# A change to a kernel

A Trainium2 kernel in Tile. Each change is traced through the code before it is run; then its result is given, and at the end why.

## The inputs

From the reference program:

~~~python
D_MODEL = 1024
BATCH = 1
SEQ = 512
DEPTH = 2
GRID_W = 64
CTX_LEN = 256
N_MIXERS = 2
NA_HEADS = 16
NA_HEAD_DIM = D_MODEL // NA_HEADS
NA_KH_MAX = 8
NA_KW = 16
NA_KB = 2 * NA_KW
NA_NCB = GRID_W // NA_KW
SG_CHUNK = 128
SG_HALF = 3 * D_MODEL
SG_GROUP_CH = 128
SG_GROUPS = SG_HALF // SG_GROUP_CH
MLP_HIDDEN = 4 * D_MODEL
N_ATTN_LAYERS = (DEPTH + N_MIXERS - 1) // N_MIXERS
N_SG_LAYERS = DEPTH // N_MIXERS
EPS = 1e-6
NEG_INF = -1e30
kernel_name = "hybrid_natten_gmlp_dit_prefix"
_drawn_inputs = setup_inputs
def setup_inputs(seed: int = 0) -> dict:
    key = jax.random.key(seed)
    ks = jax.random.split(key, 24)
    f32 = jnp.float32
    nrm = lambda k, shape, s: jax.random.normal(k, shape, f32) * s
    D = D_MODEL
    return {
        "x": nrm(ks[0], (BATCH, SEQ, D), 1.0),
        "c": nrm(ks[1], (BATCH, D), 1.0),
        "ctx": nrm(ks[2], (BATCH, CTX_LEN, D), 1.0),
        "c_ctx": nrm(ks[3], (D,), 1.0),
        "ada_w": nrm(ks[4], (DEPTH, D, 6 * D), 0.5 * D ** -0.5),
        "ada_b": nrm(ks[5], (DEPTH, 6 * D), 0.02),
        "norm1_g": 1.0 + nrm(ks[6], (DEPTH, D), 0.02),
        "norm2_g": 1.0 + nrm(ks[7], (DEPTH, D), 0.02),
        "mlp_w1": nrm(ks[8], (DEPTH, D, MLP_HIDDEN), D ** -0.5),
        "mlp_w2": nrm(ks[9], (DEPTH, MLP_HIDDEN, D), MLP_HIDDEN ** -0.5),
        "na_w_qkv": nrm(ks[10], (N_ATTN_LAYERS, D, 3 * D), D ** -0.5),
        "na_q_norm": 1.0 + nrm(ks[11], (N_ATTN_LAYERS, NA_HEAD_DIM), 0.02),
        "na_k_norm": 1.0 + nrm(ks[12], (N_ATTN_LAYERS, NA_HEAD_DIM), 0.02),
        "na_rpb": nrm(ks[13], (N_ATTN_LAYERS, NA_HEADS, 2 * NA_KH_MAX - 1, 2 * NA_KW - 1), 0.02),
        "na_w_o": nrm(ks[14], (N_ATTN_LAYERS, D, D), D ** -0.5),
        "sg_w_in": nrm(ks[15], (N_SG_LAYERS, D, 2 * SG_HALF), D ** -0.5),
        "sg_b_in": nrm(ks[16], (N_SG_LAYERS, 2 * SG_HALF), 0.02),
        "sg_ln_g": 1.0 + nrm(ks[17], (N_SG_LAYERS, SG_HALF), 0.02),
        "sg_ln_b": nrm(ks[18], (N_SG_LAYERS, SG_HALF), 0.02),
        "sg_w_s": nrm(ks[19], (N_SG_LAYERS, SG_GROUPS, SG_CHUNK, SG_CHUNK), SG_CHUNK ** -0.5),
        "sg_b_s": 1.0 + nrm(ks[20], (N_SG_LAYERS, SG_GROUPS, SG_CHUNK), 0.02),
        "sg_w_o": nrm(ks[21], (N_SG_LAYERS, SG_HALF, D), SG_HALF ** -0.5),
    }
def setup_inputs(seed=0):
    import zlib
    import numpy as np
    out = dict(_drawn_inputs(seed))
    spreads = {}
    factors = {'norm1_g': 8.0,
     'norm2_g': 4.423,
     'na_q_norm': 8.0,
     'na_k_norm': 8.0,
     'na_rpb': 26.619,
     'sg_b_in': 8.0,
     'sg_ln_g': 32.915,
     'sg_ln_b': 35.32,
     'sg_b_s': 34.1}
    for name, (base, spread) in spreads.items():
        noise = np.random.default_rng([zlib.crc32(name.encode()), seed]).standard_normal(out[name].shape)
        drawn = base * np.exp(spread * noise) if base else spread * noise
        out[name] = __import__('jax').numpy.asarray(drawn.astype(out[name].dtype))
    for name, factor in factors.items():
        out[name] = (out[name] * factor).astype(out[name].dtype)
    return out
~~~

## The kernel

This version passes the check below.

~~~python
from contextlib import ExitStack
import numpy as np
import concourse.bass as bass
import concourse.tile as tile
from concourse import mybir
from concourse.masks import make_identity
from concourse._compat import with_exitstack
F32 = mybir.dt.float32
F32R = mybir.dt.float32r
AF = mybir.ActivationFunctionType
ALU = mybir.AluOpType
AX = mybir.AxisListType
PSUM = bass.MemoryType.PSUM
P = 128
D = 1024
KC = D // P
T = 512
TC = 256
NPAIR = 8
HID = 4096
SGH = 3072
NG = 24
EPS = 1e-6
UNIT = 1536
KOFF = (0, 1, 3, 4)
COL_N1 = (0, 16)
COL_N2 = (8, 24)
COL_ADAB = 32
COL_BINU = 128
COL_CC = 152
NCOLS = 168
SECTIONS = [("qkv", NPAIR * KC, 384), ("o", KC * NPAIR, P),
            ("1a0", 128, P), ("2a0", 128, P), ("1a1", 128, P), ("2a1", 128, P),
            ("v", 6 * KC, 512),
            ("u0", 48, P), ("s0", 48, P), ("u1", 48, P), ("s1", 48, P),
            ("u2", 48, P), ("s2", 48, P), ("u3", 48, P), ("s3", 48, P),
            ("1b0", 128, P), ("2b0", 128, P), ("1b1", 128, P), ("2b1", 128, P)]
COLUMNS = sum(n * w for _, n, w in SECTIONS)
class Weights:
    def __init__(self, nc, raw_pool, pool, wall, ahead=2):
        self.nc, self.raw_pool, self.pool, self.ahead, self.wall = nc, raw_pool, pool, ahead, wall
        self.first, self.width = {}, {}
        c = 0
        for key, n, w in SECTIONS:
            self.first[key], self.width[key] = c, w
            c += n * w
        self.tiles = {}
        self.raw = {}
        self.loaded = self.done = 0
        self.more, self.parts = None, 4
    def load(self, unit, note=lambda i: None):
        while self.loaded <= min(unit, self.wall.shape[0] - 1):
            raw = self.raw_pool.tile([P, UNIT], F32, tag="raw", bufs=2, name="raw")
            note(self.nc.sync.dma_start(out=raw, in_=self.wall[self.loaded]))
            self.raw[self.loaded] = raw
            self.loaded += 1
    def casts(self, act, vec):
        self.load(self.done)
        raw = self.raw.pop(self.done)
        pool = self.more if self.more is not None and self.done % 4 == 3 else self.pool
        hi = pool.tile([P, UNIT], F32R, tag="whi", name="whi")
        lo = pool.tile([P, UNIT], F32R, tag="wlo", name="wlo")
        self.tiles[self.done] = (hi, lo)
        self.done += 1
        def part(c):
            cs = slice(c, c + UNIT // self.parts)
            act.copy(out=hi[:, cs], in_=raw[:, cs])
            vec.tensor_tensor(out=lo[:, cs], in0=raw[:, cs], in1=hi[:, cs], op=ALU.subtract)
        return [lambda c=c: part(c) for c in range(0, UNIT, UNIT // self.parts)]
    def upto(self, unit):
        while self.done <= min(unit, self.wall.shape[0] - 1):
            for part in self.casts(self.nc.scalar, self.nc.vector):
                part()
    def get(self, key, i):
        w = self.width[key]
        u, c = divmod(self.first[key] + i * w, UNIT)
        assert c + w <= UNIT
        self.upto(u + self.ahead - 1)
        hi, lo = self.tiles[u]
        return hi[:, c:c + w], lo[:, c:c + w]
@with_exitstack
def backbone_kernel(ctx: ExitStack, tc: tile.TileContext, x0T, xT, cols, ada0, ada1, qknorm, bias_t,
                    wall, wsT, bs, binv, lngb, out):
    nc = tc.nc
    vec, act, pe, pool = nc.vector, nc.scalar, nc.tensor, nc.gpsimd
    const = ctx.enter_context(tc.tile_pool(name="const", bufs=1))
    raw_pool = ctx.enter_context(tc.tile_pool(name="rawp", bufs=2))
    hp = ctx.enter_context(tc.tile_pool(name="hp", bufs=1))
    ps = ctx.enter_context(tc.tile_pool(name="ps", bufs=1, space=PSUM))
    def bank(tag, bufs):
        return ps.tile([P, 512], F32, tag=tag, bufs=bufs, name="ps_" + tag)
    def mm():
        return bank("mm", 3)
    W = Weights(nc, raw_pool, ctx.enter_context(tc.tile_pool(name="wa", bufs=3)), wall)
    ident = const.tile([P, P], F32, name="ident")
    make_identity(nc, ident)
    ones = const.tile([P, P], F32, name="ones")
    vec.memset(ones, 1.0)
    eps = const.tile([P, 1], F32, name="eps")
    vec.memset(eps, EPS)
    col = const.tile([P, NCOLS], F32, name="col")
    mod = const.tile([P, 96], F32, name="mod")
    modc = const.tile([P, 16], F32, name="modc")
    A1 = [const.tile([P, KC], F32, name=f"A1_{l}") for l in range(2)]
    A2 = [const.tile([P, KC], F32, name=f"A2_{l}") for l in range(2)]
    A1c = const.tile([P, KC], F32, name="A1c")
    def mcol(l, v, kc):
        i = (l * 6 + v) * KC + kc
        return mod[:, i:i + 1]
    def mvec(l, v):
        i = (l * 6 + v) * KC
        return mod[:, i:i + KC]
    h_hi = [hp.tile([P, T], F32R, tag=f"hh{k}", name=f"hh{k}") for k in range(KC)]
    h_lo = [hp.tile([P, T], F32R, tag=f"hl{k}", name=f"hl{k}") for k in range(KC)]
    class Norm:
        def __init__(self, sp):
            self.sp = sp
            self.acc = sp.tile([P, T], F32, tag="acc", name="acc")
        def add(self, k, xk, c0, c1, eng):
            a = self.acc[:, c0:c1]
            if k == 0:
                act.activation(out=a, in_=xk[:, c0:c1], func=AF.Square)
            else:
                sq = self.sp.tile([P, c1 - c0], F32, tag=f"sq{c1 - c0}", name="sq")
                act.activation(out=sq, in_=xk[:, c0:c1], func=AF.Square)
                eng.tensor_tensor(out=a, in0=a, in1=sq, op=ALU.add)
        def finish(self, c0, c1):
            w = c1 - c0
            sps = bank("s", 2)
            pe.matmul(sps[:, :w], lhsT=ones, rhs=self.acc[:, c0:c1], start=True, stop=True)
            r = self.sp.tile([P, T], F32, tag="rstd", name="rstd")[:, c0:c1]
            act.activation(out=r, in_=sps[:, :w], func=AF.Sqrt, scale=1.0 / D, bias=eps)
            vec.reciprocal(out=r, in_=r)
            return r
    def modulated(sp, x, r, c0, c1, A, shift, hi, lo):
        for k in range(KC):
            t = sp.tile([P, T // 2], F32, tag="nt", bufs=3, name="nt")
            xk, hk, lk = x[k][:, c0:c1], hi[k][:, c0:c1], lo[k][:, c0:c1]
            if k % 3 == 1:
                pool.tensor_tensor(out=t, in0=xk, in1=r, op=ALU.mult)
                act.activation(out=t, in_=t, func=AF.Identity, scale=A[:, k:k + 1], bias=shift(k))
                act.copy(out=hk, in_=t)
                vec.tensor_tensor(out=lk, in0=t, in1=hk, op=ALU.subtract)
            else:
                vec.scalar_tensor_tensor(out=t, in0=xk, scalar=A[:, k:k + 1], in1=r, op0=ALU.mult, op1=ALU.mult)
                act.activation(out=hk, in_=t, func=AF.Identity, bias=shift(k))
                vec.scalar_tensor_tensor(out=lk, in0=t, scalar=shift(k), in1=hk, op0=ALU.add, op1=ALU.subtract)
    in_order = tc.keep_in_program_order
    class InOrder:
        def __init__(self, engine):
            self.engine = engine
        def __getattr__(self, name):
            f = getattr(self.engine, name)
            return lambda *a, **k: in_order(f(*a, **k))
    HALVES = ((0, T // 2), (T // 2, T))
    def products(o, terms, start, stop, shared=False, eng=pe):
        n = len(terms) * 3
        i = 0
        for (ah, al), (bh, bl) in terms:
            for a, b in ((ah, bh), (ah, bl), (al, bh)):
                eng.matmul(o, lhsT=a, rhs=b, start=start and i == 0, stop=stop and i == n - 1,
                           skip_group_check=shared)
                i += 1
    def qkv_products(o, t, w, k, begin=True, shared=False, eng=pe):
        if t < 4:
            s = slice(t * P, (t + 1) * P)
            products(o[:, :384], [((h_hi[k][:, s], h_lo[k][:, s]), w)], begin and k == 0, k == KC - 1,
                     eng=eng)
        else:
            s = slice((t - 4) * P, (t - 3) * P)
            products(o[:, :256], [((hc_hi[k][:, s], hc_lo[k][:, s]), (w[0][:, P:], w[1][:, P:]))],
                     begin and k == 0, k == KC - 1, shared, eng)
    act.dma_start(out=col, in_=cols)
    cb_pool = ExitStack()
    cbp = cb_pool.enter_context(tc.tile_pool(name="cbp", bufs=1, side="right"))
    cb = cbp.tile([P, D], F32, name="cb")
    gain = const.tile([P, 2, 64], F32, name="gain")
    kgain = const.tile([P, 64], F32, name="kgain")
    hc_stack = ExitStack()
    hcp = hc_stack.enter_context(tc.tile_pool(name="hcp", bufs=1))
    hc_hi = [hcp.tile([P, TC], F32R, name=f"hch{k}") for k in range(KC)]
    hc_lo = [hcp.tile([P, TC], F32R, name=f"hcl{k}") for k in range(KC)]
    def gains(o, scale, n0):
        vec.scalar_tensor_tensor(out=o, in0=scale, scalar=1.0, in1=col[:, n0:n0 + KC],
                                 op0=ALU.add, op1=ALU.mult)
    pre_stack = ExitStack()
    pre = pre_stack.enter_context(tc.tile_pool(name="pre", bufs=1))
    cc = pre.tile([P, KC, 32], F32, name="cc")
    vec.memset(cc, 0.0)
    act.activation(out=cc[:, :, :2], in_=col[:, COL_CC:COL_CC + 16].rearrange("p (k i) -> p k i", i=2), func=AF.Silu)
    o0 = [mm(), mm(), mm(), bank("o", 1)]
    oc = bank("t", 2)
    o0 += [oc[:, :256], oc[:, 256:]]
    with pre_stack:
        x0l = pre.tile([P, KC, T], F32, name="x0l")
        x0c = pre.tile([P, KC, TC], F32, name="x0c")
        rl = pre.tile([P, T], F32, name="rl")
        rc = pre.tile([P, TC], F32, name="rc")
        junk = pre.tile([P, 1], F32, name="junk")
        x0 = [x0l[:, :, :TC], x0l[:, :, TC:], x0c]
        pe_, vec_, act_ = InOrder(pe), InOrder(vec), InOrder(act)
        def squares(i):
            sq = pre.tile([P, KC, TC], F32, tag="psq", bufs=2, name="psq")
            for ks in (slice(0, KC // 2), slice(KC // 2, KC)):
                act_.activation(out=sq[:, ks], in_=x0[i][:, ks], func=AF.Square)
            return sq
        def fold(sq):
            h = KC // 2
            vec_.tensor_tensor(out=sq[:, :h], in0=sq[:, :h], in1=sq[:, h:], op=ALU.add)
        def total(sq, n):
            sps = bank("s", 2)
            for k in range(n):
                pe_.matmul(sps[:, :TC], lhsT=ones, rhs=sq[:, k], start=k == 0, stop=k == n - 1)
            return sps[:, :TC]
        def root(total, rr):
            act_.activation(out=rr, in_=total, func=AF.Sqrt, scale=1.0 / D, bias=eps)
            vec_.reciprocal(out=rr, in_=rr)
        def ada_load(g):
            aw = []
            for k in range(0, KC, 4):
                a = pre.tile([P, 4, 2, 256], F32, tag="aw", bufs=6, name="aw")
                for j in range(4):
                    src = ada0[k + j].rearrange("p (s c) -> p s c", s=2)[:, :, g * 256:(g + 1) * 256]
                    in_order(nc.sync.dma_start(out=a[:, j], in_=src))
                aw.append(a)
            return aw
        def ada_rows(g, aw):
            r = bank("s", 2)
            for k in range(KC):
                for n in range(4):
                    ns = slice(32 * n, 32 * n + 32)
                    pe_.matmul(r[ns, :P], lhsT=cc[:, k], rhs=aw[k // 4][:, k % 4, n // 2, (n % 2) * P:(n % 2 + 1) * P],
                              start=k == 0, stop=k == KC - 1, tile_position=(0, 32 * n))
            row = pre.tile([P, P], F32, tag="row", bufs=2, name="row")
            act_.copy(out=row, in_=r[:, :P])
            return row
        def ada_cols(g, row):
            tp = bank("t", 2)
            pe_.transpose(tp[:, :P], row, ident)
            tpv = tp[:, :P].rearrange("p (s c i) -> p s c i", s=2, c=2)
            def two(ap):
                return ap.rearrange("p (s c) -> p s c", s=2)[:, :, 2 * g:2 * g + 2]
            gs = slice(2 * g, 2 * g + 2)
            for m, A, i in ((mod[:, 0:16], A1[0], 0), (modc, A1c, 1)):
                vec_.tensor_tensor(out=two(m), in0=tpv[:, :, :, i], in1=two(col[:, COL_ADAB:COL_ADAB + 16]), op=ALU.add)
                vec_.scalar_tensor_tensor(out=A[:, gs], in0=m[:, KC + 2 * g:KC + 2 * g + 2], scalar=1.0,
                                         in1=col[:, COL_N1[0] + 2 * g:COL_N1[0] + 2 * g + 2],
                                         op0=ALU.add, op1=ALU.mult)
        lat = (x0l, rl, h_hi, h_lo, A1[0], mod)
        con = (x0c, rc, hc_hi, hc_lo, A1c, modc)
        def chunks(g, tokens, first=(), then=()):
            xs, rr, hi, lo, A, B = tokens
            ks = (2 * g, 2 * g + 1)
            ts = [pre.tile([P, T], F32, tag="h32", bufs=3, name="h32")[:, :rr.shape[-1]] for k in ks]
            for step in first:
                step()
            for k, t in zip(ks, ts):
                vec_.scalar_tensor_tensor(out=t, in0=xs[:, k], scalar=A[:, k:k + 1], in1=rr, op0=ALU.mult, op1=ALU.mult)
                act_.activation(out=hi[k], in_=t, func=AF.Identity, bias=B[:, k:k + 1])
            for k, t in zip(ks, ts):
                vec_.scalar_tensor_tensor(out=lo[k], in0=t, scalar=B[:, k:k + 1], in1=hi[k], op0=ALU.add, op1=ALU.subtract)
            for step in then:
                step()
        def lat_products(k, ts=range(4)):
            for t in ts:
                qkv_products(o0[t], t, W.get("qkv", k), k, eng=pe_)
        def con_products(g):
            for k in (2 * g, 2 * g + 1):
                for t in (4, 5):
                    qkv_products(o0[t], t, W.get("qkv", k), k, begin=t != 5, shared=True, eng=pe_)
        W.ahead = 1
        act_.activation(out=junk, in_=eps, func=AF.Sqrt)
        in_order(nc.sync.dma_start(out=x0[0], in_=x0T[0]))
        in_order(nc.sync.dma_start(out=x0[1], in_=x0T[1]))
        aw = [ada_load(0)]
        W.load(0, in_order)
        aw.append(ada_load(1))
        in_order(nc.sync.dma_start(out=x0[2], in_=x0T[2]))
        W.load(1, in_order)
        aw.append(ada_load(2))
        aw.append(ada_load(3))
        for n in range(2):
            o = bank("s", 2)
            for i in range(4):
                pe_.matmul(o[:, i * P:(i + 1) * P], lhsT=cc[:, 4 * n + i, 0:1].broadcast_to([P, P]), rhs=ident,
                           start=True, stop=True)
            act_.copy(out=cb[:, n * 512:(n + 1) * 512], in_=o)
        sa = squares(0)
        ta = total(sa, KC)
        sb = squares(1)
        fold(sb)
        tb = total(sb, KC // 2)
        root(ta, rl[:, :TC])
        root(tb, rl[:, TC:])
        row = ada_rows(0, aw[0])
        cast = W.casts(act_, vec_)
        cast[0]()
        ada_cols(0, row)
        chunks(0, lat, (), cast[1:])
        sc = squares(2)
        fold(sc)
        lat_products(0)
        row = ada_rows(1, aw[1])
        lat_products(1, range(2))
        ada_cols(1, row)
        lat_products(1, range(2, 4))
        chunks(1, lat)
        tc_ = total(sc, KC // 2)
        root(tc_, rc)
        cast = W.casts(act_, vec_)
        for step in cast:
            step()
        lat_products(2)
        chunks(0, con)
        row = ada_rows(2, aw[2])
        lat_products(3, range(2))
        ada_cols(2, row)
        lat_products(3, range(2, 4))
        chunks(1, con)
        con_products(0)
        chunks(2, lat)
        con_products(1)
        lat_products(4)
        row = ada_rows(3, aw[3])
        chunks(2, con)
        lat_products(5, range(2))
        ada_cols(3, row)
        lat_products(5, range(2, 4))
        con_products(2)
        chunks(3, lat)
        lat_products(6)
        for step in W.casts(act_, vec_):
            step()
        lat_products(7)
        chunks(3, con)
        con_products(3)
        for step in W.casts(act_, vec_):
            step()
        W.ahead = 2
        act.dma_start(out=gain[:, 0], in_=qknorm[0].partition_broadcast(P))
        act.dma_start(out=gain[:, 1], in_=qknorm[0].partition_broadcast(P))
        act.dma_start(out=kgain, in_=qknorm[1].partition_broadcast(P))
        vec.tensor_scalar(out=kgain, in0=kgain, scalar1=0.125, scalar2=None, op0=ALU.mult)
        vec.tensor_tensor(out=gain, in0=gain, in1=kgain.unsqueeze(1).broadcast_to([P, 2, 64]), op=ALU.mult)
    ap_stack = ExitStack()
    otp = ap_stack.enter_context(tc.tile_pool(name="otp", bufs=1, side="right", reuse_waits="tile"))
    OT = [otp.tile([P, T], F32, tag=f"ot{p}", name=f"ot{p}") for p in range(NPAIR - 1)]
    at_stack = ExitStack()
    aq = at_stack.enter_context(tc.tile_pool(name="aq", bufs=1, reuse_waits="tile"))
    at = at_stack.enter_context(tc.tile_pool(name="at", bufs=1, reuse_waits="tile"))
    def ada_block(i):
        idx = 16 + i
        a = cbp.tile([P, D], F32, tag="adaraw", name="adaraw")
        nc.sync.dma_start(out=a, in_=ada1[i])
        vec.tensor_tensor_reduce(out=a, in0=a, in1=cb, scale=1.0, scalar=0.0, op0=ALU.mult, op1=ALU.add,
                                 accum_out=mod[:, idx:idx + 1])
        if idx % KC == KC - 1:
            s = idx - KC + 1
            vec.tensor_tensor(out=mod[:, s:s + KC], in0=mod[:, s:s + KC],
                              in1=col[:, COL_ADAB + s:COL_ADAB + s + KC], op=ALU.add)
            l, v = divmod(idx // KC, 6)
            if v == 1:
                gains(A1[l], mvec(l, 1), COL_N1[l])
            if v == 4:
                gains(A2[l], mvec(l, 4), COL_N2[l])
    NPB = 8
    NV = [3, 3, 3, 3, 3, 3]
    vv = [[at.tile([P, 256], F32R, name=f"vv{b}_{t}") for b in range(NV[t])] for t in range(6)]
    pbuf = [at.tile([P, 640], F32, name=f"pb{i}") for i in range(NPB)]
    for b in pbuf:
        pool.memset(b.rearrange("p (s k) -> p s k", s=2)[:, :, :64], 0.0)
    bt = at.tile([P, 5, 256], F32, name="bt")
    pool.memset(bt[:, 4], 0.0)
    pairs = {}
    pe_ = InOrder(pe)
    RAW_BUFS = (2, 1, 2)
    def evict(p, t, o):
        st = pairs.setdefault(p, {"raw": {}})
        if "ss" not in st:
            st["ss"] = aq.tile([P, 20], F32, tag="ss", bufs=2, name="ss")
        n, s0 = (256, t * 4) if t < 4 else (128, 16 + (t - 4) * 2)
        i = t // 2
        if i not in st["raw"]:
            st["raw"][i] = aq.tile([P, 2, n], F32, tag=f"raw{i}", bufs=RAW_BUFS[i], name=f"raw{i}")
        sq = aq.tile([P, 256], F32, tag="sqa", bufs=2, name="sqa")
        act.activation(out=sq[:, :n], in_=o[:, :n], func=AF.Square)
        act.copy(out=st["raw"][i][:, t % 2], in_=o[:, :n])
        ov = o[:, n:n + 128].rearrange("p (h d) -> p h d", h=2)
        vx = vv[t][p % NV[t]].rearrange("p (x d) -> p x d", d=64)
        vhv, vlv = vx[:, 0:4:3], vx[:, 1:3]
        act.copy(out=vhv, in_=ov)
        vec.tensor_tensor(out=vlv, in0=ov, in1=vhv, op=ALU.subtract)
        last = vec.reduce_sum(st["ss"][:, s0:s0 + n // 64], sq[:, :n].rearrange("p (h d) -> p h d", d=64),
                              axis=AX.X)
        if p > 0 and t < 4 and 4 * (p - 1) + t < 24:
            with tc.issue_after(last.ins):
                ada_block(4 * (p - 1) + t)
    def a_steps(p, ts):
        open_ = {}
        def step(t, k):
            if k == 0:
                open_[t] = mm()
            qkv_products(open_[t], t, W.get("qkv", p * KC + k), k, eng=pe_)
            if k == KC - 1:
                evict(p, t, open_[t])
        return [lambda t=t, k=k: step(t, k) for t in ts for k in range(KC)]
    def f_steps(p):
        def norm():
            st = pairs[p]
            ss, raw = st["ss"], st["raw"]
            act.activation(out=ss, in_=ss, func=AF.Sqrt, scale=1.0 / 64, bias=eps)
            vec.reciprocal(out=ss, in_=ss)
            for i, n in ((2, 4), (0, 8), (1, 8)):
                rv = raw[i].rearrange("p t (h d) -> p (t h) d", d=64)
                vec.tensor_tensor(out=rv, in0=rv, in1=ss[:, 8 * i:8 * i + n].unsqueeze(2).broadcast_to([P, n, 64]),
                                  op=ALU.mult)
            for r in (raw[0], raw[1]):
                pool.tensor_tensor(out=r[:, :, :P], in0=r[:, :, :P],
                                   in1=gain.rearrange("p h d -> p (h d)").unsqueeze(1).broadcast_to([P, 2, P]),
                                   op=ALU.mult)
        def split(srcs):
            tb = bank("t", 2)
            n = len(srcs) * P
            for i, s in enumerate(srcs):
                pe_.transpose(tb[:, i * P:(i + 1) * P], s, ident)
            hi = aq.tile([P, T], F32R, tag="th", bufs=2, name="th")[:, :n]
            lo = aq.tile([P, T], F32R, tag="tl", bufs=2, name="tl")[:, :n]
            act.copy(out=hi, in_=tb[:, :n])
            vec.tensor_tensor(out=lo, in0=tb[:, :n], in1=hi, op=ALU.subtract)
            return hi, lo
        def keys(context):
            if context:
                pairs[p]["qk"] = [[aq.tile([P, n], F32R, tag=f"{w}_{h}", name=f"{w}_{h}") for h in range(2)]
                                  for w, n in (("q1", T), ("q2", T), ("kk", 960))]
            raw, kk = pairs[p]["raw"], pairs[p]["qk"][2]
            cs = slice(T, T + TC) if context else slice(0, T)
            hi, lo = split([raw[2][:, t, :] for t in range(2)] if context else
                           [raw[t // 2][:, t % 2, P:] for t in range(4)])
            for h in range(2):
                s = slice(64 * h, 64 * h + 64)
                nc.sync.dma_start(out=kk[h][:64, cs].bitcast(F32), in_=hi[s].bitcast(F32))
                nc.sync.dma_start(out=kk[h][64:, cs].bitcast(F32), in_=lo[s].bitcast(F32))
        def queries():
            raw, (q1, q2, _) = pairs[p]["raw"], pairs[p]["qk"]
            hi, lo = split([raw[t // 2][:, t % 2, :P] for t in range(4)])
            for h in range(2):
                s = slice(64 * h, 64 * h + 64)
                nc.sync.dma_start(out=q1[h][:64].bitcast(F32), in_=hi[s].bitcast(F32))
                nc.sync.dma_start(out=q1[h][64:].bitcast(F32), in_=lo[s].bitcast(F32))
                nc.sync.dma_start(out=q2[h][:64].bitcast(F32), in_=lo[s].bitcast(F32))
                nc.sync.dma_start(out=q2[h][64:].bitcast(F32), in_=hi[s].bitcast(F32))
        return [norm, lambda: keys(True), lambda: keys(False), queries]
    def both(kk, j):
        a = 64 * KOFF[j]
        if a == 0:
            return kk[:, :T + TC].rearrange("p (s k) -> p s k", k=256)[:, 0:3:2]
        return kk[:, a:a + 2 * (T - a)].rearrange("p (s k) -> p s k", s=2)[:, :, :256]
    def s_steps(n):
        p, h = divmod(n, 2)
        sm = []
        def step(j):
            q1, q2, kk = (a[h] for a in pairs[p]["qk"])
            if j == 0:
                nc.sync.dma_start(out=bt[:, :4], in_=bias_t[n])
                sm.append(at.tile([P, 3, 4], F32, tag="sm", bufs=2, name="sm"))
            m = sm[0]
            pb = pbuf[(4 * n + j) % NPB].rearrange("p (s k) -> p s k", s=2)[:, :, 64:]
            s = bank("s", 2)
            js = slice(j * P, (j + 1) * P)
            keys = both(kk, j)
            pe_.matmul(s, lhsT=q1[:, js], rhs=keys, start=True, stop=False)
            pe_.matmul(s, lhsT=q2[:, js], rhs=keys, start=False, stop=True)
            jc = slice(j, j + 1)
            vec.tensor_tensor_reduce(out=pb, in0=s.rearrange("p (s k) -> p s k", s=2), in1=bt[:, j:5:4 - j], scale=-1.0,
                                     scalar=3e38, op0=ALU.add, op1=ALU.min, accum_out=m[:, 0, jc])
            act.activation(out=pb, in_=pb, func=AF.Exp, scale=-1.0, bias=m[:, 0, jc], accum_out=m[:, 1, jc])
            if j == 3:
                vec.reciprocal(out=m[:, 2], in_=m[:, 1])
                for i in range(4):
                    pb = pbuf[(4 * n + i) % NPB]
                    pool.tensor_scalar(out=pb[:, 64:], in0=pb[:, 64:], scalar1=m[:, 2, i:i + 1], scalar2=0.0,
                                       op0=ALU.mult, op1=ALU.add)
        return [lambda j=j: step(j) for j in range(4)]
    KEY_TILES = ((4, [(j, 384) for j in range(4)]), (5, [(j, 512) for j in range(4)]),
                 (0, [(0, 64), (1, 0)]), (1, [(0, 192), (1, 128), (2, 0)]),
                 (2, [(1, 256), (2, 128), (3, 64)]), (3, [(2, 256), (3, 192)]))
    oh, ol = h_hi, h_lo
    def rowmajor(ap):
        return ap.rearrange("p (r g c) -> p g r c", r=8, g=8)
    def v_steps(n):
        p, h = divmod(n, 2)
        vs = slice(128 * h, 128 * h + 128)
        split, o = {}, []
        def turn(i):
            kt, blocks = KEY_TILES[i]
            tb = bank("t", 2)
            cs = slice(blocks[0][0] * P, (blocks[-1][0] + 1) * P)
            for j, c0 in blocks:
                pe_.transpose(tb[:, j * P:(j + 1) * P], pbuf[(4 * n + j) % NPB][:, c0:c0 + P], ident)
            ph = at.tile([P, T], F32R, tag="ph", bufs=2, name="ph")
            pl = at.tile([P, T], F32R, tag="pl", bufs=2, name="pl")
            act.copy(out=ph[:, cs], in_=tb[:, cs])
            vec.tensor_tensor(out=pl[:, cs], in0=tb[:, cs], in1=ph[:, cs], op=ALU.subtract)
            split[i] = ph[:, cs], pl[:, cs], cs
        def multiply(i):
            if i == 0:
                o.append(bank("o", 1))
            kt = KEY_TILES[i][0]
            ph, pl, cs = split[i]
            for a, part in enumerate((ph, pl)):
                pe_.matmul(o[0][:, cs], lhsT=vv[kt][p % NV[kt]][:, vs], rhs=part, start=i == 0 and a == 0,
                           stop=i == 5 and a == 1)
        def grid(ap):
            return ap.rearrange("p (g r c) -> p g r c", g=8, r=8)
        def finish():
            main, other = slice(64 * h, 64 * h + 64), slice(64 - 64 * h, 128 - 64 * h)
            side = at.tile([P, T], F32, tag="side", bufs=1, name="side")[main]
            act.copy(out=side, in_=o[0][other])
            if p < NPAIR - 1:
                vec.tensor_tensor(out=rowmajor(OT[p][main]), in0=grid(o[0][main]), in1=grid(side), op=ALU.add)
            else:
                vec.tensor_tensor(out=side, in0=o[0][main], in1=side, op=ALU.add)
                act.copy(out=rowmajor(oh[p][main]), in_=grid(side))
                vec.tensor_tensor(out=rowmajor(ol[p][main]), in0=grid(side), in1=rowmajor(oh[p][main]), op=ALU.subtract)
        def step(i):
            if i > 1:
                multiply(i - 2)
            if i < 6:
                turn(i)
            if i == 7:
                finish()
        return [lambda i=i: step(i) for i in range(8)]
    def weave(main, fill):
        for i, e in enumerate(main):
            e()
            for f in fill[i * len(fill) // len(main):(i + 1) * len(fill) // len(main)]:
                f()
    def order(names, **steps):
        return [steps[n[0]][int(n[1:])] for n in names.split() if int(n[1:]) < len(steps[n[0]])]
    def o_halves(k):
        act.copy(out=oh[k], in_=OT[k])
        vec.tensor_tensor(out=ol[k], in0=OT[k], in1=oh[k], op=ALU.subtract)
    o_open = {}
    def o_steps(ms, ks):
        def step(m, k):
            if k == 0:
                o_open[m] = mm() if m < 3 else bank("s", 2)
            products(o_open[m], [(W.get("o", m * NPAIR + k), (oh[k], ol[k]))], k == 0, k == NPAIR - 1, eng=pe_)
        return [lambda m=m, k=k: step(m, k) for k in ks for m in ms]
    for t in range(6):
        evict(0, t, o0[t])
    f = f_steps(0)
    f[0]()
    a = a_steps(1, (0, 1, 4))
    weave([lambda: None, f[1], f[2], f[3]], a[:12] + a[12:])
    for p in range(NPAIR):
        s = s_steps(2 * p)
        v = v_steps(2 * p - 1) if p else []
        if p + 1 < NPAIR:
            fill = a_steps(p + 1, (5, 2, 3))
        else:
            fill = o_steps(range(3), range(2, 5))
        weave(order("s0 v0 v1 s1 v2 s2 v3 v4 s3 v5 v6 v7", s=s, v=v), fill)
        s = s_steps(2 * p + 1)
        v = v_steps(2 * p)
        if p + 1 < NPAIR:
            f = f_steps(p + 1)
            if p + 2 < NPAIR:
                fill = a_steps(p + 2, (0, 1, 4))
            else:
                for k in range(6):
                    o_halves(k)
                fill = o_steps(range(3), range(2))
            weave(order("f0 s0 v0 v1 s1 f1 v2 s2 v3 f2 v4 s3 v5 f3 v6 v7", s=s, v=v, f=f), fill)
        else:
            o_halves(6)
            weave(order("s0 s1 v0 v1 s2 s3 v2 v3 v4 v5 v6 v7", s=s, v=v), o_steps(range(3), range(5, 7)))
    W.ahead = 1
    weave(v_steps(2 * NPAIR - 1), o_steps((3,), range(7)))
    for f in o_steps(range(4), (7,)):
        f()
    W.ahead = 2
    at_stack.close()
    hc_stack.close()
    W.more = ctx.enter_context(tc.tile_pool(name="wb", bufs=1, reuse_waits="tile"))
    banks = [3]
    def mm():
        i = banks[0] % 6
        banks[0] += 1
        return bank(*(("mm", 3), ("mm", 3), ("mm", 3), ("t", 2), ("t", 2), ("o", 1))[i])
    xp = ctx.enter_context(tc.tile_pool(name="xp", bufs=1, reuse_waits="tile"))
    xall = xp.tile([P, KC, T], F32, name="xall")
    for i in range(2):
        ks = slice(i * KC // 2, (i + 1) * KC // 2)
        nc.sync.dma_start(out=xall[:, ks], in_=xT[:, ks])
    x = [xall[:, k] for k in range(KC)]
    def normed(nm, A, shift):
        def go(c0, c1):
            r = nm.finish(c0, c1)
            modulated(xp, x, r, c0, c1, A, shift, h_hi, h_lo)
        return go
    def residual(sec, K, hi, lo, gate, opened=(), tail=0, nm=None, then=None, dst=None):
        def wts(m):
            return [W.get(sec, m * K + k) for k in range(K)]
        def update(m, o, c0, c1, eng):
            vec.scalar_tensor_tensor(out=x[m][:, c0:c1], in0=o[:, c0:c1], scalar=gate(m), in1=x[m][:, c0:c1],
                                     op0=ALU.mult, op1=ALU.add)
            if nm is not None:
                nm.add(m, x[m], c0, c1, eng)
            if dst is not None:
                act.dma_start(out=dst[m][:, c0:c1], in_=x[m][:, c0:c1])
        for m in opened:
            update(m, opened[m], 0, T, pool)
        for m in range(len(opened), KC - tail):
            o = mm()
            w = wts(m)
            products(o, [(w[k], (hi[k], lo[k])) for k in range(K)], True, True)
            update(m, o, 0, T, pool)
        if tail:
            ms = range(KC - tail, KC)
            w = {m: wts(m) for m in ms}
            o = {m: mm() for m in ms}
            for c0, c1 in HALVES:
                for m in ms:
                    products(o[m][:, c0:c1], [(w[m][k], (hi[k][:, c0:c1], lo[k][:, c0:c1])) for k in range(K)],
                             True, True)
                    update(m, o[m], c0, c1, vec)
                if then is not None:
                    then(c0, c1)
    nm = Norm(xp)
    residual("o", NPAIR, oh, ol, lambda m: mcol(0, 2, m), o_open, tail=3, nm=nm,
             then=normed(nm, A2[0], lambda k: mcol(0, 3, k)))
    ap_stack.close()
    def mlp(l, s, ada_from, ada_to, nm, then, dst):
        with tc.tile_pool(name=f"mlp{l}", bufs=1, reuse_waits="tile") as sp:
            nxt = ada_from
            for half in range(2):
                hh, hl = [], []
                sec = f"1{s}{half}"
                def hidden(m, o):
                    r = sp.tile([P, T], F32, tag="relu", bufs=2, name="relu")
                    act.activation(out=r, in_=o, func=AF.Relu)
                    vec.scalar_tensor_tensor(out=r, in0=o, scalar=0.0, in1=r, op0=ALU.max, op1=ALU.mult)
                    a = sp.tile([P, T], F32R, tag=f"mh{m}", name=f"mh{m}")
                    b = sp.tile([P, T], F32R, tag=f"ml{m}", name=f"ml{m}")
                    act.copy(out=a, in_=r)
                    last = vec.tensor_tensor(out=b, in0=r, in1=a, op=ALU.subtract)
                    hh.append(a), hl.append(b)
                    return last
                lead = 4 if half == 0 else 0
                w = [[W.get(sec, m * KC + k) for k in range(KC)] for m in range(lead)]
                o = [mm() for m in range(lead)]
                if lead:
                    for c0, c1 in HALVES:
                        for k in range(KC):
                            for m in range(lead):
                                products(o[m][:, c0:c1], [(w[m][k], (h_hi[k][:, c0:c1], h_lo[k][:, c0:c1]))],
                                         k == 0, k == KC - 1)
                for m in range(16):
                    if m < lead:
                        om = o[m]
                    else:
                        wm = [W.get(sec, m * KC + k) for k in range(KC)]
                        om = mm()
                        products(om, [(wm[k], (h_hi[k], h_lo[k])) for k in range(KC)], True, True)
                    last = hidden(m, om)
                    for _ in range(2):
                        if nxt < ada_to:
                            with tc.issue_after(last.ins):
                                ada_block(nxt)
                            nxt += 1
                fin = half == 1
                residual(f"2{s}{half}", 16, hh, hl, lambda m: mcol(l, 5, m), tail=2 if fin else 0,
                         nm=nm if fin else None, then=then if fin else None, dst=dst if fin else None)
    nm = Norm(xp)
    mlp(0, "a", 24, 80, nm, normed(nm, A1[1], lambda k: mcol(1, 0, k)), None)
    cb_pool.close()
    with tc.tile_pool(name="sg", bufs=1, reuse_waits="tile") as sp:
        v = sp.tile([P, 4, SGH], F32, name="v")
        stats = [sp.tile([P, 6, 6], F32, name=f"st{n}") for n in range(4)]
        mv = sp.tile([P, 4, 2], F32, name="mv")
        rs = sp.tile([P, 4], F32, name="rs")
        for b in range(6):
            w = [W.get("v", b * KC + k) for k in range(KC)]
            bb = sp.tile([P, 512], F32, tag="bc", bufs=2, name="bc")
            act.dma_start(out=bb, in_=binv[b].partition_broadcast(P))
            for n in range(4):
                ns = slice(n * P, (n + 1) * P)
                o = mm()
                products(o, [((h_hi[k][:, ns], h_lo[k][:, ns]), w[k]) for k in range(KC)], True, True)
                vs = v[:, n, b * 512:(b + 1) * 512]
                vec.tensor_tensor(out=vs, in0=o, in1=bb, op=ALU.add)
                act.activation(out=vs, in_=vs, func=AF.Gelu)
                vec.bn_stats(out=stats[n][:, b], in_=vs)
        for n in range(4):
            vec.bn_aggr(out=mv[:, n], in_=stats[n])
        act.activation(out=rs, in_=mv[:, :, 1], func=AF.Sqrt, bias=eps)
        vec.reciprocal(out=rs, in_=rs)
        nmr = sp.tile([P, 4], F32, name="nmr")
        vec.scalar_tensor_tensor(out=nmr, in0=mv[:, :, 0], scalar=-1.0, in1=rs, op0=ALU.mult, op1=ALU.mult)
        def layer_norm(b):
            gl = sp.tile([P, 512], F32, tag="bc", bufs=2, name="bc")
            act.dma_start(out=gl, in_=lngb[b].partition_broadcast(P))
            gb, lb = gl[:, :256], gl[:, 256:]
            vs = v[:, :, b * 256:(b + 1) * 256]
            for n in range(4):
                act.activation(out=vs[:, n], in_=vs[:, n], func=AF.Identity, scale=rs[:, n:n + 1],
                               bias=nmr[:, n:n + 1])
            vec.tensor_tensor(out=vs, in0=vs, in1=gb.unsqueeze(1).broadcast_to([P, 4, 256]), op=ALU.mult)
            (vec if b == 0 else pool).tensor_tensor(out=vs, in0=vs, in1=lb.unsqueeze(1).broadcast_to([P, 4, 256]), op=ALU.add)
        layer_norm(0)
        nm = Norm(xp)
        for part in range(4):
            gh, gl = [], []
            for i in range(6):
                g = part * 6 + i
                if g % 2 == 0 and g < NG - 2:
                    layer_norm(g // 2 + 1)
                bsb = sp.tile([P, P], F32, tag="bsb", bufs=2, name="bsb")
                act.dma_start(out=bsb, in_=bs[g].partition_broadcast(P))
                ws = sp.tile([P, P], F32, tag="ws", bufs=2, name="ws")
                act.dma_start(out=ws, in_=wsT[g])
                o = mm()
                w = [W.get(f"u{part}", i * KC + k) for k in range(KC)]
                products(o, [(w[k], (h_hi[k], h_lo[k])) for k in range(KC)], True, True)
                u = sp.tile([P, T], F32, tag="u", bufs=3, name="u")
                act.activation(out=u, in_=o, func=AF.Gelu, bias=col[:, COL_BINU + g:COL_BINU + g + 1])
                s = bank("s", 2)
                for n in range(4):
                    pe.matmul(s[:, n * P:(n + 1) * P], lhsT=v[:, n, g * P:(g + 1) * P], rhs=ws,
                              start=True, stop=True)
                gt = sp.tile([P, T], F32, tag="gt", bufs=1, name="gt")
                vec.tensor_tensor(out=gt.rearrange("p (n t) -> p n t", n=4),
                                  in0=s.rearrange("p (n t) -> p n t", n=4),
                                  in1=bsb.unsqueeze(1).broadcast_to([P, 4, P]), op=ALU.add)
                vec.tensor_tensor(out=u, in0=u, in1=gt, op=ALU.mult)
                a = sp.tile([P, T], F32R, tag=f"gh{i}", name=f"gh{i}")
                b = sp.tile([P, T], F32R, tag=f"gl{i}", name=f"gl{i}")
                act.copy(out=a, in_=u)
                vec.tensor_tensor(out=b, in0=u, in1=a, op=ALU.subtract)
                gh.append(a), gl.append(b)
            fin = part == 3
            residual(f"s{part}", 6, gh, gl, lambda m: mcol(1, 2, m), tail=5 if fin else 0,
                     nm=nm if fin else None,
                     then=normed(nm, A2[1], lambda k: mcol(1, 3, k)) if fin else None)
    mlp(1, "b", 80, 80, None, None, out)
def _token_order():
    t = np.arange(T).reshape(8, 8, 8)
    return t.transpose(1, 0, 2).reshape(-1)
def _stationary(w):
    k, m = w.shape
    return w.reshape(k // P, P, m // P, P).transpose(2, 0, 1, 3).reshape(-1, P, P)
def _wall(f):
    p = {"qkv": f["na_w_qkv"][0].reshape(KC, P, 3, NPAIR, P).transpose(3, 0, 1, 2, 4).reshape(-1, P, 384),
         "o": _stationary(f["na_w_o"][0])}
    for l, s in ((0, "a"), (1, "b")):
        for h in range(2):
            cut = slice(h * HID // 2, (h + 1) * HID // 2)
            p[f"1{s}{h}"] = _stationary(f["mlp_w1"][l][:, cut])
            p[f"2{s}{h}"] = _stationary(f["mlp_w2"][l][cut])
    win = f["sg_w_in"][0]
    p["v"] = win[:, SGH:].reshape(KC, P, 6, 512).transpose(2, 0, 1, 3).reshape(-1, P, 512)
    for t in range(4):
        cut = slice(t * SGH // 4, (t + 1) * SGH // 4)
        p[f"u{t}"] = _stationary(win[:, cut])
        p[f"s{t}"] = _stationary(f["sg_w_o"][0][cut])
    flat = np.concatenate([p[k].transpose(1, 0, 2).reshape(P, -1) for k, _, _ in SECTIONS], 1)
    pad = -COLUMNS % UNIT
    flat = np.concatenate([flat, np.zeros((P, pad), flat.dtype)], 1)
    return flat.reshape(P, -1, UNIT).transpose(1, 0, 2)
def _bias(rpb):
    j = np.arange(4)[:, None, None]
    qt = np.arange(P)[None, :, None]
    kt = np.arange(256)[None, None, :]
    qcol = 16 * j + 8 * (qt // 64) + qt % 8
    qrow = (qt // 8) % 8
    kcol = 8 * (np.array(KOFF)[:, None, None] + kt // 64) + kt % 8
    krow = (kt // 8) % 8
    w0 = np.clip(qcol - 8, 0, 48)
    valid = (kcol >= w0) & (kcol < w0 + 16)
    rr = np.broadcast_to(krow - qrow + 7, valid.shape)
    cr = np.clip(kcol - qcol + 15, 0, 30)
    b = rpb[:, rr, cr]
    b = np.where(valid[None], b, np.float32(-1e30)).astype(rpb.dtype, copy=False)
    return b.transpose(0, 2, 1, 3)
def _arrange(i):
    f = {k: np.asarray(v) for k, v in i.items()}
    order = _token_order()
    a = {}
    xk = f["x"][0].T.reshape(KC, P, T)
    a["xT"] = xk.transpose(1, 0, 2)
    x0 = xk[:, :, order]
    a["ctxT"] = f["ctx"][0].T.reshape(KC, P, TC)
    a["x0T"] = np.stack([v.transpose(1, 0, 2) for v in (x0[:, :, :TC], x0[:, :, TC:], a.pop("ctxT"))], 0)
    def colv(v):
        return v.reshape(-1, P).T
    a["cols"] = np.concatenate(
        [colv(f["norm1_g"][0]), colv(f["norm2_g"][0]), colv(f["norm1_g"][1]), colv(f["norm2_g"][1]),
         colv(f["ada_b"].reshape(-1)), colv(f["sg_b_in"][0, :SGH]),
         np.stack([colv(f["c"][0]), colv(f["c_ctx"])], -1).reshape(P, 16)], 1)
    a["ada0"] = f["ada_w"][0, :, :2 * D].reshape(KC, P, 2 * D)
    rest = np.concatenate([f["ada_w"][0, :, 2 * D:], f["ada_w"][1]], 1)
    a["ada1"] = rest.T.reshape(-1, P, D)
    a["qknorm"] = np.concatenate([f["na_q_norm"], f["na_k_norm"]], 0)
    a["bias_t"] = _bias(f["na_rpb"][0])
    a["wall"] = _wall(f)
    a["wsT"] = f["sg_w_s"][0].transpose(0, 2, 1)
    a["bs"] = f["sg_b_s"][0]
    a["binv"] = f["sg_b_in"][0, SGH:].reshape(6, 512)
    a["lngb"] = np.concatenate([f["sg_ln_g"][0].reshape(12, 256), f["sg_ln_b"][0].reshape(12, 256)], 1)
    return {k: np.ascontiguousarray(v) for k, v in a.items()}
_ORDER = ["x0T", "xT", "cols", "ada0", "ada1", "qknorm", "bias_t", "wall", "wsT", "bs", "binv", "lngb"]
def kernel(**inputs):
    import concourse.bacc as _bacc
    from concourse.bass_utils import run_bass_kernel_spmd as _run
    arrays = _arrange(inputs)
    nc = _bacc.Bacc("TRN2", target_bir_lowering=False, num_devices=1)
    args = [nc.dram_tensor(k, arrays[k].shape, mybir.dt.from_np(arrays[k].dtype), kind="ExternalInput").ap()
            for k in _ORDER]
    args.append(nc.dram_tensor("out", (KC, P, T), F32, kind="ExternalOutput").ap())
    with tile.TileContext(nc) as tc:
        backbone_kernel(tc, *args)
    r = _run(nc, [arrays], core_ids=[0])
    got = np.asarray(r.results[0]["out"]).reshape(D, T)
    return np.ascontiguousarray(got.T)[None]
~~~

## The check

Each version is built for the chip and then run in the instruction-level simulator with its race detector on. The run must end, and the outputs must be finite and agree with the reference within bounds. A version can fail by a data race, a semaphore race, a deadlock, NaN or inf, wrong values, a read of memory that it has not written, or a refusal by the build. The simulator fills memory that was never written with NaN and refuses most reads of bytes that still belong to an earlier tile. Tile gives a tile its slot at its first write; tiles of one tag take their slots in the order in which the code first writes them, while other ready work may be reordered; a deadlock over slots is found when the kernel is built.

## Change 1, to the kernel above

~~~diff
--- before.py
+++ after.py
@@ -551,27 +551,29 @@
         evict(0, t, o0[t])
     f = f_steps(0)
     f[0]()
-    a = a_steps(1, (0, 1, 4))
-    weave([lambda: None, f[1], f[2], f[3]], a[:12] + a[12:])
+    a = a_steps(1, (0, 1, 4, 5, 2))
+    weave([lambda: None, f[1], f[2], f[3]], a)
     for p in range(NPAIR):
         s = s_steps(2 * p)
         v = v_steps(2 * p - 1) if p else []
-        if p + 1 < NPAIR:
-            fill = a_steps(p + 1, (5, 2, 3))
+        f = f_steps(p + 1) if p + 1 < NPAIR else []
+        if p + 2 < NPAIR:
+            fill = a_steps(p + 1, (3,)) + a_steps(p + 2, (0, 1))
+        elif p + 1 < NPAIR:
+            fill = a_steps(p + 1, (3,))
         else:
             fill = o_steps(range(3), range(2, 5))
-        weave(order("s0 v0 v1 s1 v2 s2 v3 v4 s3 v5 v6 v7", s=s, v=v), fill)
+        weave(order("s0 v0 v1 s1 v2 f0 v3 s2 v4 s3 f1 v5 v6 v7", s=s, v=v, f=f), fill)
         s = s_steps(2 * p + 1)
         v = v_steps(2 * p)
         if p + 1 < NPAIR:
-            f = f_steps(p + 1)
             if p + 2 < NPAIR:
-                fill = a_steps(p + 2, (0, 1, 4))
+                fill = a_steps(p + 2, (4, 5, 2))
             else:
                 for k in range(6):
                     o_halves(k)
                 fill = o_steps(range(3), range(2))
-            weave(order("f0 s0 v0 v1 s1 f1 v2 s2 v3 f2 v4 s3 v5 f3 v6 v7", s=s, v=v, f=f), fill)
+            weave(order("s0 f2 v0 v1 s1 f3 v2 v3 s2 v4 s3 v5 v6 v7", s=s, v=v, f=f), fill)
         else:
             o_halves(6)
             weave(order("s0 s1 v0 v1 s2 s3 v2 v3 v4 v5 v6 v7", s=s, v=v), o_steps(range(3), range(5, 7)))
~~~

### Trace

1. Hunks, in order.
 - Prologue: `a_steps(1, (0, 1, 4, 5, 2))`, 40 steps woven over 4 entries. Touches `mm` banks, `raw0/1/2`, `ss` and `vv[t][1]` of pair 1.
 - First weave of pair p: `f_steps(p + 1)` is built here. The fill becomes tile 3 of pair p+1 plus tiles 0 and 1 of pair p+2 (24 steps), or tile 3 alone when p = 6 (8 steps), or `o_steps` when p = 7. The order gains `f0` and `f1`. Touches `ss`, `raw*`, `th`/`tl`, `kk_h`, `t` banks, `vv`.
 - Second weave: the fill is tiles 4, 5, 2 of pair p+2. The order holds `f2` and `f3` only. Touches `raw1`, `raw2`, `th`/`tl`, `q1/q2/kk`.

2. Prologue. `weave` gives 10 fills after each of 4 entries. Tile 2 takes fills 32 to 39, so its evict comes at fill 39, after `f[3]` (entry 3). Does `raw1`, with one slot, get its new tile before pair 0's readers are coded? Those readers are `norm`, `keys(False)` and `queries`, all coded by then. Closed by `RAW_BUFS = (2, 1, 2)` together with that position.

3. Coverage of tiles. Pair 1 gets 0, 1, 4, 5, 2 in the prologue and 3 in the first weave of p = 0. Pair p+2 gets 0, 1, then 4, 5, 2 during p, and 3 in the first weave of p+1. For pair 7: 0, 1, 4, 5, 2 come during p = 5, and 3 during p = 6. Each tile is produced exactly once.

4. `vv` has three buffers per tile, fixed tiles indexed `p % NV[t]`. Pair p+2 uses the same buffer as pair p-1, and `v_steps(2 * p - 1)` still reads pair p-1 in the first weave. Is a value overwritten before it is read? The order has 14 entries: s0 0, v0 1, v1 2, s1 3, v2 4, f0 5, v3 6, s2 7, v4 8, s3 9, f1 10, v5 11, v6 12, v7 13. With 24 fills, bounds are `i * 24 // 14`. Tile 0 of pair p+2 is evicted at fill 15, which falls in entry 9 (bounds 15 to 17). Key tile 0 is multiplied by `multiply(2)` inside v4, entry 8, so it is earlier. Tile 1 is evicted at fill 23, after entry 13; key tile 1 is read in v5, entry 11. Both writes follow the reads in code order, so Tile orders them as write after read. In the second weave v reads buffer p % 3, which differs from (p+2) % 3.

5. `raw0` and `ss`, two slots: pair p+2 starts them in the first weave of p, when pair p+1 is live and pair p was finished by f3 in the preceding iteration. `raw2`: pair p+2 starts in the second weave, with pair p+1's context keys read at f1 already. `raw1`, one slot: tile 2 of p+2 is evicted at fill 23 of 24, at the end of the second weave, after f3 has been coded. These counts hold.

6. `th`/`tl`, two slots, with `kk_1` single. f1 of pair p+1 writes the new `kk[1]`, which needs the old `kk_1` free, and that needs s3 of head 2p+1 in the second weave. So the `th` of f1 and of f2 both stay held until that s3, and f3, coded after s1, wants a third `th`. Can this close a cycle? f3's PE transposes need only a `t` bank; its `act.copy(out=hi, ...)` waits. PE then continues in program order with v2, v3, s2, v4, s3, which need `t` banks for the v turns. f3 holds one `t` bank, the other one stays available from the free pool and is recycled by v2, v3, v4, because ACT and VectorE are not pinned to program order here. s needs the `s` banks and pair p's old keys and queries. The `bt` load of head 2p+1 sits on the same sync queue after the waiting `kk[1]` DMAs, but `nc.sync.dma_start(out=bt[:, :4], ...)` is not wrapped in `in_order`, so it can be issued ahead. With slots taken from a free pool there is no cycle; a strict rotation of the `t` slots would make one. This is left as a lesser risk.

7. `norm` position. f0 of pair p+1 reads all of `ss` (`act.activation(out=ss, in_=ss, func=AF.Sqrt, ...)`, 20 columns) and all of `raw[1]` (`rv = raw[i].rearrange(...)`, both t rows). Tile 3 writes `ss` columns 12 to 15 and `raw[1][:, 1]` in `evict(p+1, 3)`, called at fill 7, the eighth step. Is it always before f0?
 - p = 0: v is empty, main is s0 s1 f0 s2 s3 f1, 6 entries, 4 fills each. Fill 7 runs after s1, entry 1; f0 is entry 2. Good.
 - p = 1 to 5: bounds for entry 4 are 6 and 8, so fill 7 runs after v2; f0 is entry 5. Good by one entry.
 - p = 6: the `elif p + 1 < NPAIR` arm gives only 8 fills over the same 14 entries. Bounds `i * 8 // 14` are 0, 0, 1, 1, 2, 2, 3, 4, 4, 5, 5, 6, 6, 7, 8. Before entry 5 only fills 0 and 1 have run. Fill 7 runs after entry 13, v7.

8. So for pair 7, f0 is coded when tile 3 has had only k = 0 and 1 of its products. `pairs[7]["ss"]` exists from tile 0, and `raw[1]` exists from tile 2, so no Python error stops it. The Sqrt reads `ss` columns 12 to 15, which this tile has never written; the slot belonged to pair 5's `ss`. The multiply on `raw[1]` reads row t = 1, whose bytes are left from pair 6's `raw1`. `evict(7, 3)` is the only writer of either, and it comes later in the code, so Tile sees it as a write after these reads and no dependency can put it first.

9. Remaining places. p = 7: f is an empty list, `order` drops f0 and f1, and the 12-entry order has s and v relatively as needed. `o_halves(k)` for k up to 5 in the second weave of p = 6 follows v(11), as before. `pbuf` halves alternate by n parity (4n mod 8), unchanged.

10. Weighing. The read at p = 6 follows from code order, on every schedule: `ss[:, 12:16]` and `raw[1][:, 1]` of pair 7 are read before their only writer, while the bytes still hold earlier tiles' data. The simulator is expected to refuse that read. The slot chain through `th` is only a possible deadlock, though the build would meet it earlier if it existed. The forecast is a failure by a read of unwritten memory.

Verdict before the run: it reads memory that it has not written, or goes out of bounds (chance of passing: 3 in 100).

### Result

The version read memory that it had not written, or went out of bounds.

~~~text
RuntimeError: Attempt to read data for sbuf tensor ss_3404 (id: 478) accessed memory that's potentially conflicting with
  - ss_2478 (line 380, id: 358)
~~~

## Trying a fix

Steps 7 and 8 found this fault: at `p = 6`, pair 7's `norm` reads `ss` before `evict(7, 3)`. Likely `ss_3404` (id 478) is that tile; `ss_2478` (line 380, id 358) is the earlier owner. The eight fills must keep the 24-fill pace.

~~~diff
--- before.py
+++ after.py
@@ -561,5 +561,5 @@
             fill = a_steps(p + 1, (3,)) + a_steps(p + 2, (0, 1))
         elif p + 1 < NPAIR:
-            fill = a_steps(p + 1, (3,))
+            fill = a_steps(p + 1, (3,)) + [lambda: None] * 16
         else:
             fill = o_steps(range(3), range(2, 5))
~~~

At `p = 6` the list now has 24 entries, so fills 6 and 7 follow `v2` (entry 4), and `evict(7, 3)` is coded before `f0` (entry 5). That also covers `raw[1][:, 1]`. No tile or instruction is added. The earlier version was built, so its slot chains closed; pair 7 now follows the order of pairs 2 to 6. What remains is a new slot deadlock there or a later hidden fault, both thought small. Chance of passing: 88 in 100.

The patched version passed the check.

The run confirms that pair 7's `norm` no longer precedes `evict(7, 3)`; no chip ran the patched version. The patch cures the fault, but all eight products now precede `v3`, so the rest of that weave has no fill. "The eight fills must keep the 24-fill pace" is too strong: a list of 23 already gives `5 * 23 // 14` = 8, and moving `f0` could serve too. The slot chains built.

## Why change 1 failed

A read coded before the write that supplies its data gets no dependency on that write. That rule is Tile's, which tracks accesses in the order in which the code makes them; the order comes from the code. Before the change `f0` opened the second weave, after the whole fill `a_steps(p + 1, (5, 2, 3))` had run. A chip would be harmed: `norm` scales stale `raw[1]` rows, `evict(7, 3)` overwrites them, and `keys(False)` and `queries` use unnormalised values. Chip: not run.

The trace in hindsight. Steps 7 and 8 decided it. Steps 8 and 10 go too far in calling `evict(7, 3)` the only writer: `norm` also writes `ss` and `raw[1]` in place, but only from what it has read, so `evict(7, 3)` is the only write that supplies the values. Step 6's doubt over `th` and `t` slots rested on an assumption of free-pool recycling; as to the build, the failing version's result settles it, since the simulator reached the read, and the patched version built and passed as well. The stale `raw[1]` row of step 8 was not named by the message; the patch covers it too, since `evict(7, 3)` writes both.

To carry over. When steps are woven by a proportional fill, recompute the bounds for each branch that changes the length of the fill or of the list it is woven into, the first and last trips included, and check that the last fill that writes a tile still falls before the entry that reads the whole tile.
